# A change to a kernel

A Trainium2 kernel in Tile. Each change is traced through the code before it is run; then its result is given, and at the end why.

## The inputs

From the reference program:

~~~python
D_MODEL = 1024
BATCH = 1
SEQ = 512
DEPTH = 1
HG_HEADS = 8
HG_DK = 128
HG_DV = D_MODEL // HG_HEADS
HG_CHUNK = 64
RET_HEADS = 8
RET_DV = D_MODEL // RET_HEADS
RET_DK = RET_DV // 2
RET_CHUNK = 128
ROPE_BASE = 10000.0
EPS = 1e-6
HG_Q = HG_HEADS * HG_DK
HG_V = HG_HEADS * HG_DV
RET_Q = RET_HEADS * RET_DK
RET_V = RET_HEADS * RET_DV
SPLITS = [HG_Q, HG_Q, HG_V, HG_V, RET_Q, RET_Q, RET_V, RET_V, D_MODEL, D_MODEL]
D_IN = sum(SPLITS)
DEPTH_2 = 2
N_A_LAYERS = DEPTH_2 // 2
N_B_LAYERS = DEPTH_2 - N_A_LAYERS
CONV_WIDTH = 31
HEAD_DIM = 64
N_HEADS = D_MODEL // HEAD_DIM
N_KV_HEADS = N_HEADS // 4
GROUP = N_HEADS // N_KV_HEADS
WINDOW = 128
BLOCK = 128
N_BUCKETS = 32
MAX_DISTANCE = 128
D_FF = -(-8 * D_MODEL // (3 * 256)) * 256
NEG_INF = -1e30
_drawn_inputs = setup_inputs
def setup_inputs(seed=0):
    out = dict(first_inputs(seed))
    for name, value in second_inputs(seed + 1).items():
        if name != "x":
            out[name + "_2"] = value
    return out
def setup_inputs(seed=0):
    import zlib
    import numpy as np
    out = dict(_drawn_inputs(seed))
    spreads = {}
    factors = {'norm_g': 3.268,
     'b_ada': 3.12,
     'hg_lb_logits': 7.003,
     'hg_norm_g': 8.0,
     'ret_norm_g': 8.0,
     'conv_b_pw1_2': 3.627,
     'conv_ln_b_2': 3.868,
     'norm_kv_2': 4.274,
     'sinks_2': 8.0}
    for name, (base, spread) in spreads.items():
        noise = np.random.default_rng([zlib.crc32(name.encode()), seed]).standard_normal(out[name].shape)
        drawn = base * np.exp(spread * noise) if base else spread * noise
        out[name] = __import__('jax').numpy.asarray(drawn.astype(out[name].dtype))
    for name, factor in factors.items():
        out[name] = (out[name] * factor).astype(out[name].dtype)
    return out
~~~

## The kernel

This version passes the check below. Parts that the changes do not touch are left out, as marked.

~~~python
from contextlib import ExitStack
import numpy as np
import concourse.bass as bass
import concourse.tile as tile
from concourse import mybir
from concourse._compat import with_exitstack
F32 = mybir.dt.float32
F32R = mybir.dt.float32r
U8 = mybir.dt.uint8
AF = mybir.ActivationFunctionType
ALU = mybir.AluOpType
AX = mybir.AxisListType
PSUM = bass.MemoryType.PSUM
DRAM = bass.MemoryType.DRAM
P = 128
S = 512
D = 1024
NT = S // P
KD = D // P
EPS = 1e-6
NEG = -1e30
# ... lines 22 to 27 stand in the diff
RET_RATE = 0.6
BKT = 384
def _constants():
    c = {}
    c["ident"] = np.eye(P, dtype=np.float32)
    lv = np.zeros((P, 7, 64), np.float32)
    for i in range(7):
        w = 1 << i
# ... lines 36 to 42 left out
    ang = np.arange(S, dtype=f32)[None, :] * inv[:, None]
# ... lines 44 to 46 left out
    rel = (np.arange(S)[None, :] - np.arange(P)[:, None]).astype(np.float64)
    dec = np.where(rel[:, None, :] >= 0, np.exp(lg[None, :, None] * np.maximum(rel, 0.0)[:, None, :]), 0.0)
    c["decay"] = (0.125 * dec).astype(f32)
# ... lines 50 to 64 left out
def block_kernel(ctx: ExitStack, tc, a, out):
    nc = tc.nc
    sb = ctx.enter_context(tc.tile_pool(name="sb", bufs=1))
    psp = ctx.enter_context(tc.tile_pool(name="psp", bufs=1, space=PSUM))
    drp = ctx.enter_context(tc.tile_pool(name="drp", bufs=1, space=DRAM))
    V, A, G, T = nc.vector, nc.scalar, nc.gpsimd, nc.tensor
    mult, add, sub = ALU.mult, ALU.add, ALU.subtract
    ctx.enter_context(tc.manual_schedule(engines={mybir.EngineType.PE}))
    def const(name, shape, dt=F32):
        return sb.tile(shape, dt, name=name, tag=name)
# ... lines 75 to 81 stand in the diff
        return sb.tile([P, n], dt, name=name, tag="small", bufs=24)
    def mm_ps(name="mm"):
        return psp.tile([P, 512], F32, name=name, tag="mm", bufs=4)
    def aux_ps(name="aux"):
        return psp.tile([P, 512], F32, name=name, tag="aux", bufs=4)
    w_in, w_out = a["w_in"][0], a["w_out"][0]
    w_pw1, w_pw2 = a["conv_w_pw1_2"][0], a["conv_w_pw2_2"][0]
    w_kv, w_q, w_o = a["w_kv_2"], a["w_q_2"][0], a["w_o_2"][0]
    plan = []
    def plan_fm(w, c0):
        plan.append((w, 0, KD, [(c0, P)], None))
    def plan_pair(w, cols, perm):
        for k0 in range(0, KD, 4):
            plan.append((w, k0, 4, cols, perm))
    def plan_tm(w, nk, c0, n=512, k_off=0):
        ch = 1024 // n
        for k0 in range(0, nk, ch):
            plan.append((w, k_off + k0, min(ch, nk - k0), [(c0, n)], None))
    def perm_rot():
        def src(z):
            return lambda t: t.rearrange("p k (h z i) -> p k h z i", h=4, z=2)[:, :, :, z, :]
        def dst(z):
            return lambda t: t.rearrange("p k (z h i) -> p k z h i", h=4, z=2)[:, :, z, :, :]
        return [(src(z), dst(z)) for z in range(2)]
    def perm_q():
        def src(z):
            return lambda t: t.rearrange("p k (z i e) -> p k z i e", z=2, i=2)[:, :, z, :, :]
        def dst(z):
            return lambda t: t.rearrange("p k (i z e) -> p k i z e", z=2, i=2)[:, :, :, z, :]
# ... lines 111 to 121 left out
        for cg in range(2):
            plan_tm(w_in, KD, c0 + cg * 512)
    for cg in range(2):
# ... lines 125 to 128 left out
    for cg in range(2):
        plan_tm(w_pw2, KD, cg * 512)
    def plan_ffn(l):
        base = 0
        for half in FF:
            for m in range(base, base + half):
                plan_fm(a["ffn_w_up_2"][l], m * P)
                plan_fm(a["ffn_w_up_2"][l], DFF + m * P)
            for cg in range(2):
                plan_tm(a["ffn_w_down_2"][l], half, cg * 512, k_off=base)
            base += half
    plan_ffn(0)
    plan_fm(w_kv, 0)
    plan_fm(w_kv, P)
    plan_tm(w_kv, KD, 256, 256)
# ... lines 144 to 146 left out
    for tt in range(2):
        for cg in range(2):
            plan_tm(w_o, 4, cg * 512, k_off=4 * tt)
    plan_ffn(1)
    def load_w(w, k0, nk, cols, perm):
        n = sum(c for _, c in cols)
        w32 = sb.tile([P, nk, n], F32, name="w32", tag="w32", bufs=3)
        wv = w[k0 * P:(k0 + nk) * P, :].rearrange("(k p) n -> p k n", p=P)
        o = 0
        for c0, c in cols:
            nc.sync.dma_start(out=w32[:, :, o:o + c], in_=wv[:, :, c0:c0 + c])
# ... lines 158 to 166 stand in the diff
    taken = [0]
    def take(w, k0, c0):
        i = taken[0]
        taken[0] += 1
        while len(loaded) < min(len(plan), i + 1 + ahead):
            loaded.append(load_w(*plan[len(loaded)]))
        p = plan[i]
        assert p[1] == k0 and p[3][0][0] == c0 and p[0].tensor.name == w.tensor.name and p[0].offset == w.offset, (i, p, k0, c0)
        return loaded[i]
    def mm3(ps, lh, ll, rh, rl, start, stop):
        T.matmul(ps, lhsT=lh, rhs=rh, start=start, stop=False)
        T.matmul(ps, lhsT=lh, rhs=rl, start=False, stop=False)
        T.matmul(ps, lhsT=ll, rhs=rh, start=False, stop=stop)
    def fm_seq(w, tiles, xT, first=0, hook=None):
        xh, xl = xT
        ws, pss = [], []
        for c0, _ in tiles[:first]:
            ws.append(take(w, 0, c0))
            pss.append(mm_ps("fm"))
        for half in range(2):
            for i in range(first):
                hs = slice(half * 256, half * 256 + 256)
                for k in range(KD):
                    mm3(pss[i][:, hs], ws[i][0][:, k, :], ws[i][1][:, k, :], xh[:, k, hs], xl[:, k, hs],
                        k == 0, k == KD - 1)
                if half:
                    tiles[i][1](pss[i])
                if hook:
                    hook(half, i)
                yield
        for c0, evac in tiles[first:]:
            wh, wl = take(w, 0, c0)
            ps = mm_ps("fm")
            for k in range(KD):
                mm3(ps, wh[:, k, :], wl[:, k, :], xh[:, k, :], xl[:, k, :], k == 0, k == KD - 1)
                if k % 2 and k < KD - 1:
                    yield
            evac(ps)
            yield
    def fm_pair(w, c0, xT, evac):
        xh, xl = xT
        ps = [mm_ps(f"pair{m}") for m in range(2)]
# ... lines 209 to 220 left out
    def tm_seq(w, nk, c0, xT, evac, n=512, k_off=0, tail=1, hook=None):
        xh, xl = xT
        ch = 1024 // n
        chunks = [(k0, min(ch, nk - k0)) for k0 in range(0, nk, ch)]
        ps = [mm_ps(f"tm{t}") for t in range(NT)]
        def one(t, k0, k, wt):
            ts = slice(t * P, (t + 1) * P)
            mm3(ps[t][:, :n], xh[:, k0 + k, ts], xl[:, k0 + k, ts], wt[0][:, k, :], wt[1][:, k, :],
                k0 + k == 0, k0 + k == nk - 1)
        for k0, kk in chunks[:-tail]:
            wt = take(w, k_off + k0, c0)
            for k in range(kk):
                for t in range(NT):
                    one(t, k0, k, wt)
                    if t == 1:
                        yield
                yield
        wts = [take(w, k_off + k0, c0) for k0, _ in chunks[-tail:]]
        for t in range(NT):
            for (k0, kk), wt in zip(chunks[-tail:], wts):
                for k in range(kk):
                    one(t, k0, k, wt)
            evac(t, ps[t][:, :n])
            if hook:
                hook(t)
            yield
    side = []
    due = [0.0]
    def step():
        while side:
            try:
                next(side[0])
                return
            except StopIteration:
                side.pop(0)
    def go(gen, rate=0.0):
        for _ in gen:
            due[0] += rate
            while due[0] >= 1.0:
                due[0] -= 1.0
                step()
    def drain():
        while side:
            step()
    def rstd_of(ss, n, scale, name):
        r = small(name, n)
        V.tensor_scalar(out=r, in0=ss, scalar1=scale, scalar2=EPS, op0=mult, op1=add)
        G.tensor_tensor(out=r, in0=r, in1=mhalf[:, :n], op=ALU.pow)
        return r
    def sum_sq(x_t, name, parts=1):
# ... lines 271 to 276 left out
    def new_T(name):
        return big(name + "h", F32R, [P, KD, S]), big(name + "l", F32R, [P, KD, S])
    def transpose_t(src, t, dst):
        h, l = dst
        for q in range(2):
            ps = aux_ps("tr")
            for k in range(4):
                T.transpose(ps[:, k * P:(k + 1) * P], src[:, (4 * q + k) * P:(4 * q + k + 1) * P], ident)
            p3 = ps.rearrange("p (k q) -> p k q", k=4)
            hv, lv = h[:, 4 * q:4 * q + 4, t * P:(t + 1) * P], l[:, 4 * q:4 * q + 4, t * P:(t + 1) * P]
            A.activation(out=hv, in_=p3, func=AF.Copy)
            V.tensor_tensor(out=lv, in0=p3, in1=hv.bitcast(F32), op=sub)
    def transpose_k(src, k, evac):
        ps = aux_ps("tr")
        for t in range(NT):
            T.transpose(ps[:, t * P:(t + 1) * P], src[:, t, k * P:(k + 1) * P], ident)
        evac(k, ps)
    def split_cols(dst, g):
        h, l = dst
        def evac(k, ps):
            A.activation(out=h[:, k, :], in_=ps, func=AF.Copy, scale=g(k))
            V.scalar_tensor_tensor(out=l[:, k, :], in0=ps, scalar=g(k), in1=h[:, k, :].bitcast(F32),
                                   op0=mult, op1=sub)
        return evac
    def split_plain(dst):
        h, l = dst
        def evac(k, ps):
            A.activation(out=h[:, k, :], in_=ps, func=AF.Copy)
# ... lines 305 to 311 stand in the diff
    for t in range(NT):
        nc.sync.dma_start(out=xt[:, t, :], in_=a["x"][0, t * P:(t + 1) * P, :])
    cT = const("cT", [P, 8])
    nc.scalar.dma_start(out=cT, in_=a["c"].rearrange("o (p k) -> p (o k)", k=8))
    ident = const("ident", [P, P])
    nc.scalar.dma_start(out=ident, in_=a["ident"])
    ones = const("ones", [P, P])
    V.memset(ones, 1.0)
    mhalf = const("mhalf", [P, 32])
    V.memset(mhalf, -0.5)
    vecs = {}
    def vectors(part, items, eng):
        n = sum(c for _, _, c in items)
        vrow = scr(f"vrow{part}", (P, P))
        vcol = const(f"vcol{part}", [P, n])
        o = 0
        for name, ap, c in items:
            src = ap.rearrange("l (r q) -> (l r) q", q=P) if len(ap.shape) == 2 else ap.rearrange("(r q) -> r q", q=P)
# ... lines 330 to 341 stand in the diff
    omlb = const("omlb", [P, 8])
    l0, l1 = vecs["lb"][:, 0:8], vecs["lb"][:, 8:16]
    V.tensor_tensor(out=lbm, in0=l0, in1=l1, op=ALU.max)
    V.tensor_tensor(out=lbe[:, 0:8], in0=l0, in1=lbm, op=sub)
    V.tensor_tensor(out=lbe[:, 8:16], in0=l1, in1=lbm, op=sub)
    A.activation(out=lbe, in_=lbe, func=AF.Exp)
    V.tensor_tensor(out=lbm, in0=lbe[:, 0:8], in1=lbe[:, 8:16], op=add)
    V.reciprocal(lbm, lbm)
    V.tensor_tensor(out=lb, in0=lbe[:, 0:8], in1=lbm, op=mult)
    V.tensor_scalar(out=omlb, in0=lb, scalar1=-1.0, scalar2=1.0, op0=mult, op1=add)
    sgc = small("sgc", 8)
    A.activation(out=sgc, in_=cT, func=AF.Sigmoid)
    V.tensor_tensor(out=cT, in0=cT, in1=sgc, op=mult)
# ... lines 355 to 358 left out
    def ada_load(cols):
        w = big("wad", shape=[P, 8, 512])
        n = 512 // len(cols)
        for k0 in range(0, 8, 4):
            for i, c0 in enumerate(cols):
                nc.sync.dma_start(out=w[:, k0:k0 + 4, i * n:(i + 1) * n], in_=wa[:, k0:k0 + 4, c0:c0 + n])
        return w
    def ada_sums(w, name):
        pt = aux_ps("adat")
        for g in range(4):
            T.matmul(pt[g * 32:(g + 1) * 32, :], lhsT=cpad[:, g, :], rhs=w[:, 4 + g, :], start=True, stop=True)
        sv, st = scr(name + "v"), scr(name + "t")
        V.tensor_scalar(out=sv, in0=w[:, 0, :], scalar1=cT[:, 0:1], scalar2=None, op0=mult)
        for k in range(1, 4):
            V.scalar_tensor_tensor(out=sv, in0=w[:, k, :], scalar=cT[:, k:k + 1], in1=sv, op0=mult, op1=add)
        A.activation(out=st, in_=pt, func=AF.Copy)
        return sv, st
    xn = big("xn", shape=[P, NT, D])
    for t in range(NT):
        r = rstd_of(sum_sq(xt[:, t, :], "n1s"), 1, 1.0 / D, "n1r")
        A.activation(out=xn[:, t, :], in_=xt[:, t, :], func=AF.Copy, scale=r[:, 0:1])
    scol = const("scol", [P, 16])
    hT = new_T("hT")
    def evac_h(k, ps):
        t = scr("hs")
        A.activation(out=t, in_=ps, func=AF.Identity, scale=scol[:, 8 + k:9 + k], bias=scol[:, k:k + 1])
        A.activation(out=hT[0][:, k, :], in_=t, func=AF.Copy)
        V.tensor_tensor(out=hT[1][:, k, :], in0=t, in1=hT[0][:, k, :].bitcast(F32), op=sub)
    vh = big("vh", shape=[P, NT, D])
    def evac_v(dst, cg):
# ... lines 389 to 425 stand in the diff
    nc.gpsimd.dma_start(out=lvf, in_=a["lvl"])
    for i in range(7):
        V.tensor_copy(lvl[:, i, :].rearrange("p (o n) -> p o n", o=8),
                      lvf[:, i, :].rearrange("p (o n) -> p o n", o=1).to_broadcast([P, 8, 64]))
    oA = big("oA", shape=[P, NT, D])
    def chain(g, hg):
        ft, kt, qt, at = hg[:, 0, :], hg[:, 1, :], hg[:, 2, :], hg[:, 3, :]
        for j in range(2):
            pa = aux_ps("a0")
            for i in range(4):
                o = j * 512 + i * P
                T.matmul(pa[:, i * P:(i + 1) * P], lhsT=kt[:, o:o + P], rhs=qt[:, o:o + P], start=True, stop=True)
            V.tensor_tensor(out=at[:, j * 512:(j + 1) * 512].rearrange("p (i t) -> p i t", i=4),
                            in0=pa.rearrange("p (i t) -> p i t", i=4),
                            in1=ident.rearrange("p (o t) -> p o t", o=1).to_broadcast([P, 4, P]), op=mult)
        V.tensor_tensor(out=qt, in0=qt, in1=ft, op=mult)
        yield
        tot = ft
        off = {}
        c = 1
        while True:
# ... lines 447 to 478 left out
            if c <= 64:
# ... lines 480 to 485 left out
                tot = nt
# ... lines 487 to 505 left out
    for g in range(4):
        hg = big("hg", shape=[P, 4, 1024])
        def ev_f(j, g=g, hg=hg):
            def ev(ps):
                h = 2 * g + j
                js = slice(j * 512, (j + 1) * 512)
                sg = scr("sgf")
# ... lines 513 to 517 left out
        def ev_q(j, hg=hg):
            def ev(ps):
                sg = scr("sgq")
# ... lines 521 to 528 left out
    qkt = big("qkt", shape=[P, 2, 2, 2, S])
    def rotate(dst):
        got = {}
        def ev(m, ps):
            x1, x2 = scr(f"rx{m}1"), scr(f"rx{m}2")
# ... lines 534 to 538 left out
            r1, r2 = scr("r1"), scr("r2")
            V.tensor_tensor(out=r1, in0=got[0][0], in1=got[1][1], op=sub)
            V.tensor_tensor(out=r2, in0=got[0][1], in1=got[1][0], op=add)
            for hh in range(4):
                for z, r in ((0, r1), (1, r2)):
                    p0 = (hh % 2) * 64 + z * 32
                    nc.sync.dma_start(out=dst[p0:p0 + 32, hh // 2, :], in_=r[hh * 32:(hh + 1) * 32, :])
        return ev
    for ni, base in ((0, 4 * D), (1, 4 * D + 512)):
        for gp in range(2):
            go(fm_pair(w_in, base + gp * 256, hT, rotate(qkt[:, ni, gp])), HG_RATE)
    rv = big("rv", shape=[P, NT, D])
    for cg in range(2):
        go(tm_seq(w_in, KD, 5 * D + cg * 512, hT, evac_v(rv, cg)), HG_RATE)
# ... lines 553 to 562 stand in the diff
            sts[h] = [st[0][:, 0:512], st[1][:, 0:384], st[2][:, 0:256], st[2][:, 256:384]]
            for j in range(4):
                n = 512 - j * P
                pa = aux_ps("rs")
                T.matmul(pa[:, :n], lhsT=kh[:, j * P:(j + 1) * P], rhs=qh[:, j * P:], start=True, stop=True)
                V.tensor_tensor(out=sts[h][j], in0=pa[:, :n], in1=dec[:, :n], op=mult)
        def outputs(h):
            po = aux_ps("ro")
            for t in range(4):
                for s in range(t + 1):
# ... lines 573 to 581 stand in the diff
            outputs(h)
            yield
    def head_norm(o, g_ap, name):
        ss = small(name + "ss", 32)
        for t in range(NT):
            sq = mid("sq")
            A.activation(out=sq, in_=o[:, t, :], func=AF.Square)
            V.tensor_reduce(out=ss[:, t * 8:(t + 1) * 8], in_=sq.rearrange("p (h e) -> p h e", h=8), axis=AX.X, op=add)
        r = rstd_of(ss, 32, 1.0 / P, name + "r")
        gr = bcast_row(name + "g", g_ap)
        for t in range(NT):
            o3 = o[:, t, :].rearrange("p (h e) -> p h e", h=8)
            r3 = r[:, t * 8:(t + 1) * 8].rearrange("p (h e) -> p h e", e=1)
            G.tensor_tensor(out=o3, in0=o3, in1=r3.to_broadcast([P, 8, P]), op=mult)
            G.tensor_tensor(out=o[:, t, :], in0=o[:, t, :], in1=gr, op=mult)
    head_norm(oA, a["hg_norm_g"][0], "hn")
    def ev_gate(o, cg, silu):
        def ev(t, ps):
            sg = scr("gs")
            A.activation(out=sg, in_=ps, func=AF.Sigmoid)
            if silu:
                V.tensor_tensor(out=sg, in0=ps, in1=sg, op=mult)
            ov = o[:, t, cg * 512:(cg + 1) * 512]
            V.tensor_tensor(out=ov, in0=ov, in1=sg, op=mult)
        return ev
    gb = bcast_row("gb", a["b_ada"][0, 2 * D:])
# ... lines 608 to 616 stand in the diff
            js = slice(j * 512, (j + 1) * 512)
            V.tensor_tensor(out=gb[:, js], in0=pg, in1=gb[:, js], op=add)
            yield
    wdT = const("wdT", [P, KD, 4, 8])
# ... lines 621 to 633 stand in the diff
                T.transpose(pw[:, k * 32:(k + 1) * 32], wd[:, (4 * q + k) * P:(4 * q + k + 1) * P], ident[:32, :32])
            for k in range(4):
                V.tensor_copy(wdT[:, 4 * q + k].rearrange("p s b -> p b s"),
                              pw[:, k * 32:(k + 1) * 32].rearrange("p (b s) -> p b s", s=4))
        wds = drp.tile([4, KD, P, 8], F32, name="wds", tag="wds")
        for s in range(4):
            nc.gpsimd.dma_start(out=wds[s].rearrange("i f b -> f i b"), in_=wdT[:, :, s, :])
        for s in range(4):
            nc.gpsimd.dma_start(out=wcol[s * 32:(s + 1) * 32].rearrange("p i (g b) -> p (i g) b", b=8),
                                in_=wds[s].rearrange("i (g f) b -> f (i g) b", f=32))
# ... lines 644 to 652 stand in the diff
        go(tm_seq(w_in, KD, 7 * D + cg * 512, hT, ev_gate(oA, cg, False)), RET_RATE)
    drain()
    head_norm(oB, a["ret_norm_g"][0], "rn")
    for cg in range(2):
        go(tm_seq(w_in, KD, 6 * D + cg * 512, hT, ev_gate(oB, cg, True)))
    x = big("x2", shape=[P, NT, D])
    for t in range(NT):
        nc.sync.dma_start(out=x[:, t, :], in_=a["x"][0, t * P:(t + 1) * P, :])
    mT = new_T("mT")
    def ev_m(cg):
        g = ev_gate(oB, cg, False)
        def ev(t, ps):
            g(t, ps)
            cs_ = slice(cg * 512, (cg + 1) * 512)
            V.tensor_tensor(out=oA[:, t, cs_], in0=oA[:, t, cs_], in1=oB[:, t, cs_], op=add)
        return ev
    def m_transposes(ks):
        for k in ks:
            transpose_k(oA, k, split_plain(mT))
            yield
    go(tm_seq(w_in, KD, 8 * D, hT, ev_m(0)))
    m0 = tm_seq(w_in, KD, 8 * D + 512, hT, ev_m(1))
    next(m0), next(m0)
    side.append(m_transposes(range(4)))
    go(m0, 0.3)
    drain()
    def residual(cg, scale=None):
        def ev(t, ps):
            xv = x[:, t, cg * 512:(cg + 1) * 512]
# ... lines 682 to 688 left out
    def norm_row(x_t, g_row, name, dst=None):
        ss = sum_sq(x_t, name + "s", 2)
        s1 = small(name + "t", 1)
        V.tensor_tensor(out=s1, in0=ss[:, 0:1], in1=ss[:, 1:2], op=add)
        r = rstd_of(s1, 1, 1.0 / D, name + "r")
        d = mid(name) if dst is None else dst
        V.scalar_tensor_tensor(out=d, in0=x_t, scalar=r[:, 0:1], in1=g_row, op0=mult, op1=mult)
        return d
    def last_projection(gens, dst, g_row, pre=None):
# ... lines 698 to 701 left out
        def hook(t):
# ... lines 703 to 705 left out
            if t >= 2:
                transpose_t(xs[t - 2], t - 2, dst)
        go(gens(1, ev, hook))
        def rest(half, i):
            if half == 0 and i < 2:
                transpose_t(xs[2 + i], 2 + i, dst)
        return rest
    fgr = bcast_row("fgr", a["final_g"])
    cvT = new_T("cvT")
    side.append(m_transposes(range(4, 8)))
    wo0 = tm_seq(w_out, KD, 0, mT, residual(0, gb))
    for _ in range(5):
        next(wo0)
    drain()
    go(wo0)
    nmr = bcast_row("nmr", a["norm_mix_2"][0])
    xs = {}
    def wo_hook(t):
        xv = norm_row(x[:, t, :], fgr, "fg", dst=x[:, t, :])
        xs[t] = norm_row(xv, nmr, "nx")
        if t >= 3:
            transpose_t(xs[t - 3], t - 3, cvT)
    go(tm_seq(w_out, KD, 512, mT, residual(1, gb), tail=2, hook=wo_hook))
    transpose_t(xs[1], 1, cvT)
# ... lines 730 to 738 stand in the diff
        G.memset(apad[:, i, :30], 0.0)
        G.memset(apad[:, i, 30 + S:], 0.0)
    taps = []
    def on_vector(i, ap_):
        acc = aux_ps("acc")
        def tap(j):
            w = wdT[:, i, j % 4, j // 4:j // 4 + 1]
            if j == 0:
                V.tensor_scalar(out=acc, in0=ap_[:, 0:S], scalar1=w, scalar2=col("b_dw", i), op0=mult, op1=add)
            else:
                V.scalar_tensor_tensor(out=yc[:, i, :] if j == TAPS - 1 else acc, in0=ap_[:, j:j + S], scalar=w,
                                       in1=acc, op0=mult, op1=add)
        for j in range(TAPS):
            taps.append(lambda j=j: tap(j))
    ptaps = []
    def on_pool(i, ap_):
        def tap(j):
            w = wdT[:, i, j % 4, j // 4:j // 4 + 1]
            if j == 0:
                A.activation(out=yc[:, i, :], in_=ap_[:, 0:S], func=AF.Identity, scale=w, bias=col("b_dw", i))
            else:
                pr = scr("pr")
                A.activation(out=pr, in_=ap_[:, j:j + S], func=AF.Copy, scale=w)
                G.tensor_tensor(out=yc[:, i, :], in0=yc[:, i, :], in1=pr, op=add)
        for j in range(TAPS):
            ptaps.append(lambda j=j: tap(j))
    def on_tensor(i, ap_):
        ad = drp.tile([P, S + 32], F32, name="ad", tag="ad", bufs=2)
        nc.sync.dma_start(out=ad, in_=ap_)
        rt = big("rt", shape=[P, 4, S + 28])
        for s in range(4):
            nc.sync.dma_start(out=rt[s * 32:(s + 1) * 32, :, :],
                              in_=ad[:, s:s + S + 28].rearrange("(g f) u -> f g u", g=4))
        wg = mid("wg", (P, 32, 32))
        G.tensor_tensor(out=wg, in0=m32.rearrange("p (o f) -> p o f", o=1).to_broadcast([P, 32, 32]),
                        in1=wcol[:, i, :].rearrange("p (n o) -> p n o", o=1).to_broadcast([P, 32, 32]), op=mult)
        def products():
            py = aux_ps("py")
            for b in range(8):
                for g in range(4):
# ... lines 779 to 788 stand in the diff
        box = {}
        def ev_a(ps, box=box):
# ... lines 791 to 800 stand in the diff
                on_pool(i, ap_)
            else:
                late.append(on_tensor(i, ap_))
# ... lines 804 to 809 stand in the diff
            n += 1
            for _ in range(2 if n % 4 else 1):
                if taps:
                    taps.pop(0)()
            for _ in range(1):
                if ptaps:
# ... lines 816 to 861 stand in the diff
        wu, wdn = a["ffn_w_up_2"][l], a["ffn_w_down_2"][l]
        base = 0
        for hf, half in enumerate(FF):
            hh = big("hidh", F32R, [P, 8, S])
            hl = big("hidl", F32R, [P, 8, S])
            tl = []
            for i in range(half):
                box = {}
                def ev_g(ps, box=box):
                    sg = scr("fs")
                    A.activation(out=sg, in_=ps, func=AF.Sigmoid)
                    V.tensor_tensor(out=sg, in0=ps, in1=sg, op=mult)
                    box["s"] = sg
                def ev_u(ps, i=i, box=box, hh=hh, hl=hl):
                    hd = scr("hd")
                    V.tensor_tensor(out=hd, in0=ps, in1=box["s"], op=mult)
                    A.activation(out=hh[:, i, :], in_=hd, func=AF.Copy)
                    V.tensor_tensor(out=hl[:, i, :], in0=hd, in1=hh[:, i, :].bitcast(F32), op=sub)
                tl += [((base + i) * P, ev_g), (DFF + (base + i) * P, ev_u)]
            go(fm_seq(wu, tl, fT, first=3 if hf == 0 else 0, hook=first_hook if hf == 0 else None))
            def gens(cg, ev, hook, base=base, half=half, hh=hh, hl=hl, hf=hf):
                return tm_seq(wdn, half, cg * 512, (hh, hl), ev, k_off=base, hook=hook,
                              tail=2 if hf == 2 and cg else 1)
# ... lines 885 to 889 left out
            base += half
    fT0 = new_T("fT0")
    rest0 = last_projection(lambda cg, ev, hook: tm_seq(w_pw2, KD, cg * 512, sT, ev, hook=hook, tail=2 if cg else 1),
                            fT0, bcast_row("nf0", a["norm_ffn_2"][0]))
# ... lines 894 to 896 left out
    def bias_rows():
        oh = scr("oh", (32, BKT))
        nc.gpsimd.dma_start(out=oh, in_=a["onehot"])
        ng = scr("ng", (16, BKT))
# ... lines 901 to 903 left out
        nc.gpsimd.dma_start(out=snk, in_=bass.AP(tensor=sap.tensor, offset=sap.offset, ap=[[0, P], [1, 16]]))
        pb = aux_ps("pb")
        T.matmul(pb[:16, :BKT], lhsT=rb, rhs=oh, start=True, stop=True)
        V.tensor_tensor(out=ng, in0=pb[:16, :BKT], in1=ng, op=add)
        nc.gpsimd.dma_start(out=brow, in_=ng.rearrange("h (o v) -> h o v", o=1).to_broadcast([16, P, BKT]))
    an = [None] * NT
    def last_ffn0(gens):
        bias_rows()
        go(gens(0, residual(0), None))
        def hook(t):
# ... lines 914 to 941 stand in the diff
    qTb = big("qTb", shape=[P, 4, 2, S])
    def q_proj(tt):
        for ip in range(2):
            def ev(m, ps, ip=ip):
                A.activation(out=qTb[:, tt * 2 + ip, m, :], in_=ps, func=AF.Copy)
            yield from fm_pair(w_q, tt * 512 + ip * 128, aT, ev)
    groups = [(kv, n) for kv in range(4) for n in range(NT)]
    live, scs = {}, {}
    def att_a(i):
# ... lines 951 to 955 left out
        sc = mid("sc", (P, 4, 256))
        scs[i] = sc
        for hp in range(2):
            pa = aux_ps("sc")
            for m in range(2):
                T.matmul(pa[:, m * nk:(m + 1) * nk], lhsT=qTb[rows, tt * 2 + hp, m, n * P:(n + 1) * P],
                         rhs=kT[rows, tt, (n - 1) * P + k0:(n + 1) * P], start=True, stop=True)
            V.scalar_tensor_tensor(out=sc[:, 2 * hp:2 * hp + 2, k0:],
                                   in0=pa[:, :2 * nk].rearrange("p (m k) -> p m k", m=2), scalar=0.125,
                                   in1=bias[:, kv * 4 + 2 * hp:kv * 4 + 2 * hp + 2, k0:], op0=mult, op1=add)
        m4, es, sm = small("m4", 4), small("es", 4), small("sm", 4)
        sk = snk[:, kv * 4:kv * 4 + 4]
        V.tensor_reduce(out=m4, in_=sc[:, :, k0:], axis=AX.X, op=ALU.max)
        V.tensor_tensor(out=m4, in0=m4, in1=sk, op=ALU.max)
        V.tensor_tensor(out=es, in0=sk, in1=m4, op=sub)
        V.tensor_scalar(out=m4, in0=m4, scalar1=-1.0, scalar2=None, op0=mult)
        A.activation(out=es, in_=es, func=AF.Exp)
# ... lines 973 to 975 left out
        V.tensor_tensor(out=sm, in0=sm, in1=es, op=add)
# ... lines 977 to 996 left out
        live[i] = pT
# ... lines 998 to 1009 left out
        A.activation(out=oh, in_=p3, func=AF.Copy)
        V.tensor_tensor(out=ol, in0=p3, in1=oh.bitcast(F32), op=sub)
# ... lines 1012 to 1028 left out
    def wo_part(tt, cg, ev, hook=None, tail=1):
        return tm_seq(w_o, 4, cg * 512, (oT[0][:, 4 * tt:], oT[1][:, 4 * tt:]), ev, k_off=4 * tt, hook=hook, tail=tail)
    for _ in range(7):
        step()
    for cg in range(2):
        go(wo_part(0, cg, residual(cg)), 0.75)
    drain()
# ... lines 1036 to 1039 left out
    def last_ffn1(gens):
        go(gens(0, residual(0), None))
        def hook(t):
# ... lines 1043 to 1067 left out
~~~

## The check

Each version is built for the chip and then run in the instruction-level simulator with its race detector on. The run must end, and the outputs must be finite and agree with the reference within bounds. A version can fail by a data race, a semaphore race, a deadlock, NaN or inf, wrong values, a read of memory that it has not written, or a refusal by the build. The simulator fills memory that was never written with NaN and refuses most reads of bytes that still belong to an earlier tile. Tile gives a tile its slot at its first write; tiles of one tag take their slots in the order in which the code first writes them, while other ready work may be reordered; a deadlock over slots is found when the kernel is built.

## Change 1, to the kernel above

~~~diff
--- before.py
+++ after.py
@@ -22,6 +22,7 @@
 DFF = 2816
 KF = DFF // P
 TAPS = 31
+AHEAD = 300
 ON_VECTOR = (1, 2, 4)
 ON_POOL = (0, 3)
 HG_RATE = 0.5
@@ -75,7 +76,7 @@
     def big(name, dt=F32, shape=None):
         return sb.tile(shape or [P, 4096], dt, name=name, tag="big", bufs=7)
     def scr(name, shape=(P, 512), dt=F32):
-        return sb.tile(list(shape), dt, name=name, tag="scr", bufs=7)
+        return sb.tile(list(shape), dt, name=name, tag="scr", bufs=6)
     def mid(name, shape=(P, 1024), dt=F32):
         return sb.tile(list(shape), dt, name=name, tag="mid", bufs=7)
     def small(name, n, dt=F32):
@@ -158,9 +159,10 @@
             o += c
         hi = sb.tile([P, nk, n], F32R, name="whi", tag="whi", bufs=3)
         lo = sb.tile([P, nk, n], F32R, name="wlo", tag="wlo", bufs=3)
-        for src, dst in perm or [(lambda t: t, lambda t: t)]:
-            A.activation(out=dst(hi), in_=src(w32), func=AF.Copy)
-            V.tensor_tensor(out=dst(lo), in0=src(w32), in1=dst(hi).bitcast(F32), op=sub)
+        with tc.high_priority(offset=AHEAD):
+            for src, dst in perm or [(lambda t: t, lambda t: t)]:
+                A.activation(out=dst(hi), in_=src(w32), func=AF.Copy)
+                V.tensor_tensor(out=dst(lo), in0=src(w32), in1=dst(hi).bitcast(F32), op=sub)
         return hi, lo
     ahead = 2
     loaded = []
@@ -305,7 +307,7 @@
             V.tensor_tensor(out=l[:, k, :], in0=ps, in1=h[:, k, :].bitcast(F32), op=sub)
         return evac
     def bcast_row(name, ap, n=D):
-        t = sb.tile([P, n], F32, name=name, tag="row", bufs=2)
+        t = sb.tile([P, n], F32, name=name, tag="row", bufs=3)
         nc.sync.dma_start(out=t, in_=bass.AP(tensor=ap.tensor, offset=ap.offset, ap=[[0, P], [1, n]]))
         return t
     xt = big("xt", shape=[P, NT, D])
@@ -330,12 +332,14 @@
             eng.dma_start(out=vrow[o:o + c], in_=src)
             vecs[name] = vcol[:, o:o + c]
             o += c
-        pv = aux_ps("pv")
-        T.transpose(pv[:, :n], vrow[:n], ident[:n, :n])
-        V.tensor_copy(vcol, pv[:, :n])
+        def finish():
+            pv = aux_ps("pv")
+            T.transpose(pv[:, :n], vrow[:n], ident[:n, :n])
+            V.tensor_copy(vcol, pv[:, :n])
+        return finish
     def col(name, i=0):
         return vecs[name][:, i:i + 1]
-    vectors(0, [("norm_g", a["norm_g"], 8), ("b_ada", a["b_ada"], 24), ("lb", a["hg_lb_logits"], 16)], nc.scalar)
+    vectors(0, [("norm_g", a["norm_g"], 8), ("b_ada", a["b_ada"], 24), ("lb", a["hg_lb_logits"], 16)], nc.scalar)()
     lbm = const("lbm", [P, 8])
     lb = const("lb", [P, 8])
     lbe = const("lbe", [P, 16])
@@ -389,37 +393,34 @@
         def ev(t, ps):
             A.activation(out=dst[:, t, cg * 512:(cg + 1) * 512], in_=ps, func=AF.Copy)
         return ev
-    def modulation():
-        ws = {}
-        for fp in range(KD // 2):
-            ws[fp] = ada_load((fp * 256, D + fp * 256))
-            if fp == 0:
-                continue
-        for fp in range(KD // 2):
-            parts = ada_sums(ws[fp], "ada")
-            yield
-            ps = aux_ps("adap")
-            for j in range(4):
-                for i, part in enumerate(parts):
-                    T.matmul(ps[:, j:j + 1], lhsT=part[:, j * P:(j + 1) * P], rhs=ones[:, 0:1],
-                             start=(i == 0), stop=(i == 1))
-            o = 2 * fp
-            sh, gm, ba = scol[:, o:o + 2], scol[:, 8 + o:10 + o], vecs["b_ada"]
-            V.tensor_tensor(out=sh, in0=ps[:, 0:2], in1=ba[:, o:o + 2], op=add)
-            V.scalar_tensor_tensor(out=gm, in0=ps[:, 2:4], scalar=1.0, in1=ba[:, o + 8:o + 10], op0=add, op1=add)
-            V.tensor_tensor(out=gm, in0=gm, in1=vecs["norm_g"][:, o:o + 2], op=mult)
-            for k in (o, o + 1):
-                transpose_k(xn, k, evac_h)
-            yield
-    side.append(modulation())
-    step(), step(), step()
+    def ada_columns(fp, parts):
+        ps = aux_ps("adap")
+        for j in range(4):
+            for i, part in enumerate(parts):
+                T.matmul(ps[:, j:j + 1], lhsT=part[:, j * P:(j + 1) * P], rhs=ones[:, 0:1],
+                         start=(i == 0), stop=(i == 1))
+        o = 2 * fp
+        sh, gm, ba = scol[:, o:o + 2], scol[:, 8 + o:10 + o], vecs["b_ada"]
+        V.tensor_tensor(out=sh, in0=ps[:, 0:2], in1=ba[:, o:o + 2], op=add)
+        V.scalar_tensor_tensor(out=gm, in0=ps[:, 2:4], scalar=1.0, in1=ba[:, o + 8:o + 10], op0=add, op1=add)
+        V.tensor_tensor(out=gm, in0=gm, in1=vecs["norm_g"][:, o:o + 2], op=mult)
+        for k in (o, o + 1):
+            transpose_k(xn, k, evac_h)
+    NF = KD // 2
+    wads = [ada_load((fp * 256, D + fp * 256)) for fp in range(NF)]
+    parts = [ada_sums(wads[0], "ada")]
+    ada_columns(0, parts[0])
+    parts.append(ada_sums(wads[1], "ada"))
     v0 = tm_seq(w_in, KD, 2 * D, hT, evac_v(vh, 0))
-    for i in range(3):
-        step()
-        for _ in range(4):
-            next(v0)
-    drain()
-    go(v0)
+    for fp in range(NF):
+        if fp < NF - 1:
+            for _ in range(4):
+                next(v0)
+            ada_columns(fp + 1, parts[fp + 1])
+            if fp + 2 < NF:
+                parts.append(ada_sums(wads[fp + 2], "ada"))
+        else:
+            go(v0)
     go(tm_seq(w_in, KD, 2 * D + 512, hT, evac_v(vh, 1)))
     lvl = mid("lvl", (P, 7, 512), U8)
     lvf = scr("lvf", (P, 7, 64))
@@ -553,10 +554,12 @@
     drain()
     oB = big("oB", shape=[P, NT, D])
     def retention():
-        sts = {}
+        sts, decs = {}, {}
+        def table(hp):
+            decs[hp] = mid("dec", (P, 2, 512))
+            nc.gpsimd.dma_start(out=decs[hp], in_=a["decay"][:, 2 * hp:2 * hp + 2, :])
         def scores(h):
-            dec = scr("dec")
-            nc.gpsimd.dma_start(out=dec, in_=a["decay"][:, h, :])
+            dec = decs[h // 2][:, h % 2, :]
             qh = qkt[(h % 2) * 64:(h % 2) * 64 + 64, 0, h // 4, (h % 4) // 2, :]
             kh = qkt[(h % 2) * 64:(h % 2) * 64 + 64, 1, h // 4, (h % 4) // 2, :]
             st = [scr(f"st{i}") for i in range(3)]
@@ -573,9 +576,13 @@
                     T.matmul(po[:, t * P:(t + 1) * P], lhsT=sts[h][s][:, (t - s) * P:(t - s + 1) * P],
                              rhs=rv[:, s, h * P:(h + 1) * P], start=(s == 0), stop=(s == t))
             A.activation(out=oB[:, :, h * P:(h + 1) * P], in_=po.rearrange("p (t e) -> p t e", t=4), func=AF.Copy)
+        table(0), table(1)
+        yield
         scores(0)
         yield
         for h in range(8):
+            if h % 2 and h < 5:
+                table(h // 2 + 2)
             if h < 7:
                 scores(h + 1)
                 yield
@@ -608,9 +615,11 @@
     def gate_mod():
         for j in range(2):
             w = ada_load((2 * D + j * 512,))
-            yield
+            for _ in range(8):
+                yield
             parts = ada_sums(w, "adg")
-            yield
+            for _ in range(4):
+                yield
             pg = aux_ps("pg")
             for i, part in enumerate(parts):
                 T.matmul(pg, lhsT=ones, rhs=part, start=(i == 0), stop=(i == 1))
@@ -621,13 +630,15 @@
     wcol = const("wcol", [P, KD, 32])
     m32 = const("m32", [P, 32])
     def small_weights():
-        vectors(1, [("norm_mix", a["norm_mix_2"], 16), ("norm_ffn", a["norm_ffn_2"], 16),
+        fin = vectors(1, [("norm_mix", a["norm_mix_2"], 16), ("norm_ffn", a["norm_ffn_2"], 16),
                     ("b_pw1", a["conv_b_pw1_2"], 16), ("b_dw", a["conv_b_dw_2"], 8), ("ln_g", a["conv_ln_g_2"], 8),
                     ("ln_b", a["conv_ln_b_2"], 8), ("norm_kv", a["norm_kv_2"], 8)], nc.gpsimd)
         wd = mid("wd", (32, D))
         V.memset(wd, 0.0)
         nc.gpsimd.dma_start(out=wd[:TAPS], in_=a["conv_w_dw_2"][0])
-        yield
+        for _ in range(16):
+            yield
+        fin()
         for q in range(2):
             pw = aux_ps("pw")
             for k in range(4):
@@ -644,9 +655,14 @@
         for s in range(4):
             G.tensor_copy(m32[s * 32:(s + 1) * 32], ident[s * 32:(s + 1) * 32, s * 32:(s + 1) * 32])
         yield
-    side.append(retention())
-    side.append(gate_mod())
-    side.append(small_weights())
+    def both(*gens):
+        gens = list(gens)
+        while gens:
+            for g in list(gens):
+                if next(g, g) is g:
+                    gens.remove(g)
+            yield
+    side.append(both(retention(), gate_mod(), small_weights()))
     for cg in range(2):
         go(tm_seq(w_in, KD, 3 * D + cg * 512, hT, ev_gate(oA, cg, True)), RET_RATE)
     for cg in range(2):
@@ -730,9 +746,6 @@
     def rest_cv(half, i):
         if half == 0 and i < 2:
             transpose_t(xs[2 + i], 2 + i, cvT)
-    bp2 = bcast_row("bp2", a["conv_b_pw2_2"][0])
-    for t in range(NT):
-        G.tensor_tensor(out=x[:, t, :], in0=x[:, t, :], in1=bp2, op=add)
     yc = big("yc", shape=[P, KD, S])
     apad = big("apad", shape=[P, 7, S + 32])
     for i in range(7):
@@ -779,10 +792,7 @@
                     T.matmul(py[g * 32:(g + 1) * 32, :], lhsT=wg[:, g * 8 + b, :], rhs=rt[:, g, 4 * b:4 * b + S],
                              start=(b == 0), stop=(b == 7))
             A.activation(out=yc[:, i, :], in_=py, func=AF.Identity, bias=col("b_dw", i))
-            finished(i)
         return products
-    def finished(i):
-        pass
     tiles = []
     late = []
     for i in range(KD):
@@ -791,10 +801,11 @@
             box["a"] = ps
         def ev_g(ps, i=i, box=box):
             sg = scr("gl")
-            A.activation(out=sg, in_=ps, func=AF.Sigmoid, bias=col("b_pw1", 8 + i))
             ap_ = apad[:, i % 7, :]
-            V.scalar_tensor_tensor(out=ap_[:, 30:30 + S], in0=box["a"], scalar=col("b_pw1", i), in1=sg,
-                                   op0=add, op1=mult)
+            with tc.high_priority(offset=AHEAD):
+                A.activation(out=sg, in_=ps, func=AF.Sigmoid, bias=col("b_pw1", 8 + i))
+                V.scalar_tensor_tensor(out=ap_[:, 30:30 + S], in0=box["a"], scalar=col("b_pw1", i), in1=sg,
+                                       op0=add, op1=mult)
             if i in ON_VECTOR:
                 on_vector(i, ap_)
             elif i in ON_POOL:
@@ -804,6 +815,11 @@
                 if len(late) > 1:
                     late.pop(0)()
         tiles += [(i * P, ev_a), (D + i * P, ev_g)]
+    bp2 = bcast_row("bp2", a["conv_b_pw2_2"][0])
+    for t in range(NT):
+        for cg in range(2):
+            xv = x[:, t, cg * 512:(cg + 1) * 512]
+            G.tensor_tensor(out=xv, in0=xv, in1=bp2[:, cg * 512:(cg + 1) * 512], op=add)
     def conv_main():
         n = 0
         for _ in fm_seq(w_pw1, tiles, cvT, first=2, hook=rest_cv):
@@ -816,46 +832,58 @@
                     ptaps.pop(0)()
             yield
     go(conv_main())
+    def stats(i):
+        y = yc[:, i, :]
+        V.tensor_tensor(out=y, in0=y, in1=shift, op=sub)
+        sq = scr("lsq")
+        A.activation(out=sq, in_=y, func=AF.Square)
+        for q, src in enumerate((y, sq)):
+            for t in range(NT):
+                o = (q * NT + t) * KD + i
+                T.matmul(pc[:, o:o + 1], lhsT=src[:, t * P:(t + 1) * P], rhs=ones[:, 0:1], start=True, stop=True)
+    pm = aux_ps("pm")
+    for j, i in enumerate((0, 1)):
+        T.matmul(pm, lhsT=ones, rhs=yc[:, i, :], start=(j == 0), stop=(j == 1))
+    shift = mid("shift", (P, S))
+    V.tensor_scalar(out=shift, in0=pm, scalar1=1.0 / 256, scalar2=None, op0=mult)
+    pc = aux_ps("pc")
+    for i in (0, 1, 2, 5):
+        stats(i)
     while taps or ptaps:
         if taps:
             taps.pop(0)()
         if ptaps:
             ptaps.pop(0)()
-    for f in late:
-        f()
-    pm = aux_ps("pm")
-    for k in range(KD):
-        T.matmul(pm, lhsT=ones, rhs=yc[:, k, :], start=(k == 0), stop=(k == KD - 1))
-    mean = scr("mean")
-    V.tensor_scalar(out=mean, in0=pm, scalar1=1.0 / D, scalar2=None, op0=mult)
-    for k in range(KD):
-        V.tensor_tensor(out=yc[:, k, :], in0=yc[:, k, :], in1=mean, op=sub)
-    pvv = aux_ps("pvv")
-    for k in range(KD):
-        sq = scr("lsq")
-        A.activation(out=sq, in_=yc[:, k, :], func=AF.Square)
-        T.matmul(pvv, lhsT=ones, rhs=sq, start=(k == 0), stop=(k == KD - 1))
-    var = scr("var")
-    V.tensor_scalar(out=var, in0=pvv, scalar1=1.0 / D, scalar2=EPS, op0=mult, op1=add)
-    vdg = scr("vdg")
+    late.pop(0)()
+    assert not late
+    for i in (4, 3, 6, 7):
+        stats(i)
+    tot = small("tot", 8)
+    V.tensor_reduce(out=tot, in_=pc[:, :8 * KD].rearrange("p (q k) -> p q k", k=KD), axis=AX.X, op=add)
+    V.tensor_scalar(out=tot, in0=tot, scalar1=1.0 / D, scalar2=None, op0=mult)
+    vr = small("vr", 8)
+    V.tensor_tensor(out=vr[:, 0:4], in0=tot[:, 0:4], in1=tot[:, 0:4], op=mult)
+    V.scalar_tensor_tensor(out=vr[:, 0:4], in0=tot[:, 4:8], scalar=EPS, in1=vr[:, 0:4], op0=add, op1=sub)
+    G.tensor_tensor(out=vr[:, 0:4], in0=vr[:, 0:4], in1=mhalf[:, :4], op=ALU.pow)
+    V.tensor_tensor(out=vr[:, 4:8], in0=vr[:, 0:4], in1=tot[:, 0:4], op=mult)
     id4 = ident.rearrange("p (o t) -> p o t", o=1).to_broadcast([P, NT, P])
-    V.tensor_tensor(out=vdg.rearrange("p (i t) -> p i t", i=NT), in0=var.rearrange("p (i t) -> p i t", i=NT),
-                    in1=id4, op=mult)
-    vc = small("vc", NT)
-    V.tensor_reduce(out=vc, in_=vdg.rearrange("p (i t) -> p i t", i=NT), axis=AX.X, op=add)
-    G.tensor_tensor(out=vc, in0=vc, in1=mhalf[:, :NT], op=ALU.pow)
-    V.tensor_tensor(out=vdg.rearrange("p (i t) -> p i t", i=NT), in0=id4,
-                    in1=vc.rearrange("p (i o) -> p i o", o=1).to_broadcast([P, NT, P]), op=mult)
-    prs = aux_ps("prs")
-    T.matmul(prs, lhsT=ones, rhs=vdg, start=True, stop=True)
+    pln = []
+    for q in range(2):
+        dg = scr(f"dg{q}")
+        V.tensor_tensor(out=dg.rearrange("p (i t) -> p i t", i=NT), in0=id4,
+                        in1=vr[:, 4 * q:4 * q + 4].rearrange("p (i o) -> p i o", o=1).to_broadcast([P, NT, P]), op=mult)
+        pb = aux_ps(f"pln{q}")
+        T.matmul(pb, lhsT=ones, rhs=dg, start=True, stop=True)
+        pln.append(pb)
     sT = new_T("sT")
     for k in range(KD):
         z = scr("z")
-        V.tensor_tensor(out=z, in0=yc[:, k, :], in1=prs, op=mult)
-        V.tensor_scalar(out=z, in0=z, scalar1=col("ln_g", k), scalar2=col("ln_b", k), op0=mult, op1=add)
+        V.tensor_tensor(out=z, in0=yc[:, k, :], in1=pln[0], op=mult)
+        V.tensor_tensor(out=z, in0=z, in1=pln[1], op=sub)
         sg = scr("zs")
-        A.activation(out=sg, in_=z, func=AF.Sigmoid)
-        V.tensor_tensor(out=z, in0=z, in1=sg, op=mult)
+        A.activation(out=sg, in_=z, func=AF.Sigmoid, scale=col("ln_g", k), bias=col("ln_b", k))
+        A.activation(out=z, in_=z, func=AF.Identity, scale=col("ln_g", k), bias=col("ln_b", k))
+        (V if k == 0 else G).tensor_tensor(out=z, in0=z, in1=sg, op=mult)
         A.activation(out=sT[0][:, k, :], in_=z, func=AF.Copy)
         V.tensor_tensor(out=sT[1][:, k, :], in0=z, in1=sT[0][:, k, :].bitcast(F32), op=sub)
     def ffn(l, fT, first_hook, last):
@@ -914,28 +942,43 @@
             ss = sum_sq(x[:, t, :], "ans", 2)
             s1 = small("ant", 1)
             V.tensor_tensor(out=s1, in0=ss[:, 0:1], in1=ss[:, 1:2], op=add)
-            r = rstd_of(s1, 1, 1.0 / D, "anr")
+            rs[t] = rstd_of(s1, 1, 1.0 / D, "anr")
             an[t] = mid("an")
-            A.activation(out=an[t], in_=x[:, t, :], func=AF.Copy, scale=r[:, 0:1])
+            V.scalar_tensor_tensor(out=an[t], in0=x[:, t, :], scalar=rs[t][:, 0:1], in1=gkv, op0=mult, op1=mult)
+            if t >= 2:
+                transpose_t(an[t - 2], t - 2, kvT)
         go(gens(1, residual(1), hook))
+    rs = {}
+    kvT = new_T("kvT")
+    gkv = bcast_row("gkv", a["norm_kv_2"])
     ffn(0, fT0, rest0, last_ffn0)
-    kvT, aT = new_T("kvT"), new_T("aT")
-    ev_kv = split_cols(kvT, lambda k: col("norm_kv", k))
-    ev_aq = split_cols(aT, lambda k: col("norm_mix", 8 + k))
-    for k in range(KD):
-        ps = aux_ps("tr")
+    aT = new_T("aT")
+    gaq = bcast_row("gaq", a["norm_mix_2"][1])
+    def rest_kv(half, i):
+        if half == 0 and i < 2:
+            transpose_t(an[2 + i], 2 + i, kvT)
+    def q_norm(t):
+        d = mid("aq")
+        V.scalar_tensor_tensor(out=d, in0=x[:, t, :], scalar=rs[t][:, 0:1], in1=gaq, op0=mult, op1=mult)
+        return d
+    def q_transposes():
+        d = q_norm(0)
         for t in range(NT):
-            T.transpose(ps[:, t * P:(t + 1) * P], an[t][:, k * P:(k + 1) * P], ident)
-        ev_kv(k, ps)
-        ev_aq(k, ps)
+            yield
+            dn = q_norm(t + 1) if t + 1 < NT else None
+            yield
+            transpose_t(d, t, aT)
+            d = dn
     kT = mid("kT", (P, 2, S))
     vv = mid("vv", (P, NT, 256))
     def ev_k(m):
         return lambda ps: A.activation(out=kT[:, m, :], in_=ps, func=AF.Copy)
     def ev_vv(t, ps):
         A.activation(out=vv[:, t, :], in_=ps, func=AF.Copy)
-    go(fm_seq(w_kv, [(0, ev_k(0)), (P, ev_k(1))], kvT))
-    go(tm_seq(w_kv, KD, 256, kvT, ev_vv, n=256))
+    go(fm_seq(w_kv, [(0, ev_k(0)), (P, ev_k(1))], kvT, first=2, hook=rest_kv))
+    side.append(q_transposes())
+    go(tm_seq(w_kv, KD, 256, kvT, ev_vv, n=256), 0.7)
+    drain()
     bias = big("bias", shape=[P, 16, 256])
     nc.sync.dma_start(out=bias, in_=bass.AP(tensor=brow.tensor, offset=brow.offset + 127,
                                             ap=[[BKT - 1, P], [P * BKT, 16], [1, 256]]))
~~~

### Trace

1. Diff hunk by hunk.
   - `AHEAD = 300` is added. Tag "scr" goes from 7 to 6 slots of 2048 B.
   - `load_w`: its A and V splits run under `tc.high_priority`.
   - `bcast_row`: tag "row" goes from 2 to 3 slots of 4096 B.
   - `vectors` now returns `finish`, which holds the transpose of `vrow` (tag "scr") and the copy to `vcol`.
   - Modulation is unrolled: four `wads` (tag "big"), with `ada_columns` between parts of `v0`.
   - `retention`: the decay table moves from "scr" to "mid", one per head pair.
   - `gate_mod`: 8 yields before `ada_sums` and 4 after it. `small_weights`: 16 yields before `fin()`. `both` runs the three generators in rounds.
   - `bp2` moves after the tile list and is split in halves. `finished` goes. GLU evacuations get high priority.
   - LayerNorm: shifted one-column sums in `pc` (aux), with `tot`, `vr` and two diagonals.
   - `an` is scaled by a `gkv` row and transposed by token tile. `aT` is filled from side work.

2. Space. "scr" gives back 2048 B and "row" adds 4096 B, so growth is 2048 B per partition. "mid" keeps 7 slots, and `dec` (P, 2, 512) is 4096 B, equal to the default (P, 1024). The growth is small and the total cannot be formed from the printed lines.

3. `vectors(0, ...)()` calls `finish` at once, so `lb` still reads a written `vcol`. For part 1, `fin()` precedes the rest of `small_weights`, and `drain()` ends it before the convolution reads `col("b_dw", i)`. Closed for who writes the bytes. The lifetime of `vrow` is taken up in step 6.

4. Modulation on "big", 7 slots. In order of first write: `xt`, then `xn` is written before the wads in code position or after them, and either way `xt`, `xn` and four wads make 6. `hTh` takes the seventh. `hTl` waits for `xt`, whose last reader is the write of `xn`, or for `wads[0]`, read by `ada_sums(wads[0], "ada")`. Neither waits on `hTl`. `vh` takes a slot freed by the other. In "scr", `parts[0]` and `parts[1]` hold at most 4, plus one `hs` from `evac_h`, within 6. `ada_columns(fp + 1, ...)` fills features 2fp+2 and 2fp+3 after `v0` has used 2fp and 2fp+1, and four `next` calls cover two k values of two yields each. This closes.

5. `retention` on "mid". `table(0), table(1)` give heads 0-3. At h=1, `table(2)`; at h=3, `table(3)`, before `scores(4)` and `scores(6)`: h=1 loads pair 2 before `scores(2)`, h=3 loads pair 3 before `scores(4)`. Each table exists before its read. The first `dec` is released after `scores(1)`. No fault here.

6. What does each round of `both` hold in "scr"? Order within a round is retention, gate_mod, small_weights.
   - Round 1: tables; `ada_load`; `vrow1` is written by DMA.
   - Round 2: `scores(0)`. Round 3: `scores(1)`. Round 4: `outputs(0)`. Thereafter, up to h = 6, an odd round 2h+3 has `scores(h+1)` and an even round 2h+4 has `outputs(h)`.
   - gate_mod yields in rounds 1-8, runs `ada_sums(w, "adg")` in round 9, and reads `parts` by `T.matmul(pg, lhsT=ones, rhs=part, ...)` in round 13.
   - small_weights yields in rounds 1-16. `T.transpose(pv[:, :n], vrow[:n], ...)` comes in round 17.
   So `vrow1` keeps one slot over rounds 1-17, and `sv` and `st` of `ada_sums` keep two over rounds 9-13.

7. Round 3 by hand. `vrow1` 1, head 0's `st` tiles 3, head 1's first two 2: six. Head 1's third must wait for `outputs(0)`. The score tiles `pa` of j=2 and j=3 stay in two of 4 aux slots, so `po` finds a free one. `outputs(0)` reads only `sts[0]`, runs, and frees three. Is seven demanded of six already a deadlock? Not by itself, since the tensor engine, kept in code order by `tc.manual_schedule(engines={mybir.EngineType.PE})`, can still reach `outputs(0)`.

8. Rounds 9 and 10. `scores(4)`: `vrow1`, head 3's three and head 4's first two fill the six. `pa` j=2 and j=3 wait in aux. `ada_sums` puts `pt` in a third aux slot, whose reader `A.activation(out=st, in_=pt, ...)` also waits for "scr". `po` of `outputs(3)` takes the fourth. It runs and frees head 3's three slots. They go, in the order of first writes, to head 4's third, `sv` and `st`, apart from any short-lived `gs`. Still alive, though nothing is spare.

9. Rounds 11 and 12. The held "scr" slots are `vrow1` (until round 17), head 4's three (until `outputs(4)`, round 12), and `sv` and `st` (until the `pg` matmul, round 13). That is 6 of 6. `scores(5)` issues four matmuls into four `pa` tiles. Each is released only by `V.tensor_tensor(out=sts[h][j], in0=pa[:, :n], in1=dec[:, :n], op=mult)`, and j=0 already needs a new "scr" slot, as do j=1 and j=2, while j=3 writes the same third tile as j=2. None can be written, so all four aux slots stay held.

10. Next on the tensor engine among side work is `outputs(4)`, starting with `po = aux_ps("ro")`, a fifth aux tile of 4. It waits for a `pa`, the `pa` waits for "scr", and every "scr" holder is released only by a tensor-engine instruction at or after `outputs(4)`. The cycle is closed. Could `sv` or `st` be allotted later to leave room? No, tiles of one tag are first written in code order, and `ada_sums` in round 9 precedes `scores(5)`. Could `outputs(4)` precede the four scores? No, PE order is fixed.

11. Would the earlier arrangement meet this? There `dec` and two heads' three tiles made 7 of 7, `vrow` was consumed at once, and the three generators ran one after another. The count agrees with the old constant, so the model of slots holds.

12. Remaining places. `stats` order: i in (0, 1, 2, 5), then (4, 3, 6, 7). Variance is E[y²] + EPS − E[y]² of shifted values, and y·rstd − mean·rstd matches `pln`. Each one-column matmul into `pc` has `start=True`; the Trainium skill's PSUM page says that clears bits of the bank and not data, and nothing accumulates there. `ones` and `mhalf[:, :4]` are written early. The GpSimd operands `z`, `sg`, `x`, `bp2`, `vr` and `mhalf` lie in SBUF. `gkv`, `rs` and `kvT` are bound before `ffn(0, ...)` calls the hook. `q_transposes` reads `rs[t]` and `x` after the last hook. No fault was found in these.

13. Weighing. The one finding is the cycle of steps 9 and 10, over tags "scr" and "aux". It follows from the counts, the code order of first writes and the fixed PE order, whatever the timing, and the build looks for it before any value is computed. The forecast is a deadlock over slots found when the kernel is built.

Verdict before the run: it deadlocks (chance of passing: 7 in 100).

### Result

The version deadlocked.

~~~text
DeadlockException: Deadlock detected!
Tile nmr_4061 (needed by I-4062, InstDMACopy from kernel.py::311) is waiting for a slot of tag 'row' of pool 'sb' (bufs=3); all of that tag's slots are held by fgr_3893, gb_2407, rng_3288.
Tile st0_2738 (needed by I-2743, InstTensorTensor from kernel.py::571) is waiting for a slot of tag 'scr' of pool 'sb' (bufs=6); all of that tag's slots are held by adgt_2692, adgv_2691, st0_2671, st1_2672, st2_2673, vrow1_2441.
Tile whi_2837 (needed by I-2839, InstActivation from kernel.py::164) is waiting for a slot of tag 'whi' (without tag= or offset=, a tile's tag is its name) of pool 'sb' (bufs=3); all of that tag's slots are held by whi_2613, whi_2704, whi_2761.
Tile ro_2771 (needed by I-2772, InstMatmult from kernel.py::576) is waiting for a slot of tag 'aux' of pool 'psp' (bufs=4); all of that tag's slots are held by rs_2741, rs_2744, rs_2747, rs_2750.
Tile w32_3018 (needed by I-3019, InstDMACopy from kernel.py::158) is waiting for a slot of tag 'w32' (without tag= or offset=, a tile's tag is its name) of pool 'sb' (bufs=3); all of that tag's slots are held by w32_2835, w32_2892, w32_2988.
Tile x2_3578 (needed by I-3579, InstDMACopy from kernel.py::676) is waiting for a slot of tag 'big' of pool 'sb' (bufs=7); all of that tag's slots are held by hTh_134, hTl_135, oA_603, oB_2380, qkt_1474, rv_2024, wad_2832.
If the tiles on a line above must be live at the same time, raise bufs= for their tag or give some of them another tag.
  line 1107, in kernel: with tile.TileContext(nc) as tc:
~~~

## Trying a fix

Steps 9 and 10 found it: `st0_2738` finds 'scr' (bufs=6) held by `vrow1_2441`, `adgv_2691`, `adgt_2692` and `st0_2671` to `st2_2673`; `ro_2771` finds 'aux' held by four `rs` tiles. A repair must free one 'scr' slot; 'mid' can house the long-lived `vrow` without more space.

~~~diff
--- before.py
+++ after.py
@@ -325,5 +325,5 @@
     def vectors(part, items, eng):
         n = sum(c for _, _, c in items)
-        vrow = scr(f"vrow{part}", (P, P))
+        vrow = mid(f"vrow{part}", (P, P))
         vcol = const(f"vcol{part}", [P, n])
         o = 0
~~~

In round 11 head 5's first tile gets the sixth slot, three `pa` wait, and `po` takes the fourth aux slot. In round 13 `pg` does likewise, and its matmuls free `sv` and `st`. The space total stays. The main risk is a later fault in the rewritten LayerNorm or `kvT` part that the deadlock hid; passing is likelier than not. Chance of passing: 76 in 100.

The patched version passed the check.

The pass confirms that one "scr" slot fewer in use breaks the cycle, and that the space fits; the patched version was not run on a chip. The patch cures the fault for the check and keeps the interleaving; it gives up one "mid" slot while each `vrow` lives. "must free one 'scr' slot" is too strong: calling `outputs(h)` before `scores(h + 1)` would also open the cycle, at the cost of that lookahead.

## Why change 1 failed

The rule, from the code and the message: a slot is freed only after its tile's last access, which for the tiles here is a read. The last reader of each of the six "scr" tiles lies behind the waiting first matmul of `outputs(4)` in the tensor engine's fixed order under `manual_schedule`. The readers of the four `rs` tiles are vector-engine multiplications, which wait for a "scr" slot for head 5's scores. Before the change, `vrow` was transposed at once and the three generators ran one after another, so neither it nor the sums of `gate_mod` stayed in "scr" beside two heads' scores.

On a chip. The build stops while the instructions are being ordered, so no program exists and nothing reaches a chip.

The trace in hindsight. Steps 9 and 10 decided it, and both hold. The result also agrees with step 7: the full demand on "scr" in round 3 did not stop the build, which got as far as head 5's scores in round 11. The patched version keeps every slot count of the failing one, so its pass also settles the space total that step 2 left open. It bears out step 12 as well, whose values the failing version never reached. No deciding step rested on a left-out line.

To carry over. When generators that share a slot tag are changed from one after another to interleaved, or that tag loses a slot, list round by round which tiles each holds across its yields. Check that at least one evacuation can still get a slot before the fixed tensor order needs another PSUM tile.
